# A change to a kernel

A Trainium2 kernel in raw Bass. Each change is traced through the code before it is run; then its result is given, and at the end why.

## The inputs

From the reference program:

~~~python
D_MODEL = 1024
BATCH = 1
SEQ = 1024
DEPTH = 1
DEC_BATCH = 8
DEC_SEQ = 4
PAST_LEN = 4096
PAGE_SIZE = 128
A_HEADS = 8
A_KDIM = 128
A_VDIM = D_MODEL // A_HEADS
A_KW = A_HEADS * A_KDIM
A_VW = A_HEADS * A_VDIM
A_CHUNK = 64
B_QHEADS = 16
B_KVHEADS = 2
B_HDIM = 64
B_GROUP = B_QHEADS // B_KVHEADS
B_QW = B_QHEADS * B_HDIM
B_KVW = B_KVHEADS * B_HDIM
WINDOW = 128
EPS = 1e-6
NEG = -1e30
SPLITS = (A_KW, A_KW, A_VW, A_VW, B_QW, B_KVW, B_KVW, B_QW, D_MODEL, D_MODEL)
IN_COLS = A_KW + A_KW + A_VW + A_VW + B_QW + B_KVW + B_KVW + B_QW + D_MODEL + D_MODEL
kernel_name = "hgrn2_swa_sink_gated_hybrid_step"
_drawn_inputs = setup_inputs
def setup_inputs(seed: int = 0) -> dict:
    key = jax.random.key(seed)
    ks = jax.random.split(key, 16)
    L = min(WINDOW, PAST_LEN)
    f32 = jnp.float32
    return {
        "x_prompt": jax.random.normal(ks[0], (BATCH, SEQ, D_MODEL), f32),
        "x_sample": jax.random.normal(ks[1], (DEC_BATCH, DEC_SEQ, D_MODEL), f32),
        "state_hgrn": 0.5 * jax.random.normal(ks[2], (DEPTH, DEC_BATCH, A_HEADS, A_KDIM, A_VDIM), f32),
        "cache_k": jax.random.normal(ks[3], (DEPTH, DEC_BATCH, L, B_KVHEADS, B_HDIM), f32),
        "cache_v": jax.random.normal(ks[4], (DEPTH, DEC_BATCH, L, B_KVHEADS, B_HDIM), f32),
        "norm_in": 1.0 + 0.02 * jax.random.normal(ks[5], (DEPTH, D_MODEL), f32),
        "w_in": jax.random.normal(ks[6], (DEPTH, D_MODEL, IN_COLS), f32) * D_MODEL ** -0.5,
        "lb_logits": 0.5 * jax.random.normal(ks[7], (DEPTH + 1, A_KW), f32),
        "a_gnorm": 1.0 + 0.02 * jax.random.normal(ks[8], (DEPTH, A_VDIM), f32),
        "b_sinks": 0.5 * jax.random.normal(ks[9], (DEPTH, B_QHEADS), f32),
        "w_pa": jax.random.normal(ks[10], (DEPTH, A_VW, D_MODEL), f32) * A_VW ** -0.5,
        "w_pb": jax.random.normal(ks[11], (DEPTH, B_QW, D_MODEL), f32) * B_QW ** -0.5,
        "w_out": jax.random.normal(ks[12], (DEPTH, D_MODEL, D_MODEL), f32) * D_MODEL ** -0.5,
        "norm_final": 1.0 + 0.02 * jax.random.normal(ks[13], (D_MODEL,), f32),
    }
def setup_inputs(seed=0):
    import zlib
    import numpy as np
    out = dict(_drawn_inputs(seed))
    spreads = {}
    factors = {'a_gnorm': 22.662, 'b_sinks': 200.0, 'norm_final': 20.54, 'w_pb': 4.859}
    for name, (base, spread) in spreads.items():
        noise = np.random.default_rng([zlib.crc32(name.encode()), seed]).standard_normal(out[name].shape)
        drawn = base * np.exp(spread * noise) if base else spread * noise
        out[name] = __import__('jax').numpy.asarray(drawn.astype(out[name].dtype))
    for name, factor in factors.items():
        out[name] = (out[name] * factor).astype(out[name].dtype)
    return out
~~~

## The kernel

This version passes the check below. Parts that the changes do not touch are left out, as marked.

~~~python
from contextlib import ExitStack
import concourse.bass as bass
from concourse import mybir
F32 = mybir.dt.float32
F32R = mybir.dt.float32r
I32 = mybir.dt.int32
ALU = mybir.AluOpType
ACT = mybir.ActivationFunctionType
P = 128
D = 1024
KT = D // P
SEQ = 1024
NB, DEC = 8, 4
NS = NB * DEC
T = SEQ + NS
NC = SEQ // P
SLOTS = 3
W = T // SLOTS
HEADS = 8
QH, HD = 16, 64
EPS = 1e-6
QU = 4
OFFSET = -1e33
CLAMP = 85.0
OFF = dict(q=0, f=1024, i=2048, z=3072, qb=4096, kb=5120, vb=5248, zb=5376, ga=6400, gb=7424)
class Steps:
    def __init__(self, order):
        self.base, self.names, self.now, total = {}, {}, {}, 0
        for phase, names, rounds, skip in order:
            assert len(set(names)) == len(names), phase
            self.base[phase], self.names[phase], self.now[phase] = total - skip, names, skip
            total += len(names) * rounds - skip
    def at(self, where, step):
        phase, i = where
        return i * len(self.names[phase]) + (self.base[phase] + self.names[phase].index(step) + 1)
    def tick(self, where, step):
        phase = where[0]
        want = self.names[phase][self.now[phase] % len(self.names[phase])]
        assert want == step, f"{phase}: {step} stands where {want} is due"
        self.now[phase] += 1
        return 1
class Blocks:
    def __init__(self, first, per, i):
        self.first, self.per, self.i = first, per, i
    def __call__(self, k):
        return (self.i * self.per + (self.first + k), (self.first + k) % 2,
                self.i * (self.per // 2) + (self.first + k) // 2)
def hybrid_step(nc, x_prompt, x_sample, state_hgrn, cache_k, cache_v, norm_in, w_in, lb_logits, a_gnorm,
# ... lines 49 to 65 left out
    act = Steps([
# ... lines 67 to 74 left out
        ("swa_l", exps + [f"pt{n}" for n in range(0, NC, 2)], 1, 0),
        ("swa_s", ["g0", "g1", "g2", "ct0", "es0_0", "es1_0"] + [f"p{u}" for u in range(4)] + ["pt", "g3", "g4", "g5"], 1, 0),
        ("gb", [f"g{n}" for n in range(6)], HEADS // 2 - 1, 0),
        ("split_b", tiles8("h"), 1, 0),
        ("split_m", tiles8("h"), 1, 0),
# ... lines 80 to 121 left out
    with ctx:
        def sb(name, shape, dt=F32, where=ctx):
            return where.enter_context(nc.sbuf_tensor(name, shape, dt))
        def sem(name):
            return ctx.enter_context(nc.semaphore(name))
        pj = [ctx.enter_context(nc.psum_tensor(f"pj{g}", [P, 512], F32)) for g in range(SLOTS)]
        ps_a, ps_b, ps_c, ps_d, ps_e = [ctx.enter_context(nc.psum_tensor(f"ps_{n}", [P, 512], F32)) for n in "abcde"]
# ... lines 129 to 171 left out
        S = sb("S", [P, NC, P], where=area)
        s0 = sb("s0", [P, NB, P], where=area)
        v_exp = sb("v_exp", [P, NB, P], where=area)
        E = sb("E", [P, NC + NB], where=area)
# ... lines 176 to 188 left out
        swa = ExitStack()
        zb = sb("zb", [P, T], where=swa)
        k_out = sb("k_out", [P, 2, P], where=swa)
        dist = sb("dist", [P, 2 * P], where=swa)
        bias = sb("bias", [P, 2, 2 * P], where=swa)
# ... lines 194 to 196 left out
        PT = sb("PT", [P, 3, 4, P], where=swa)
# ... lines 198 to 237 left out
        act_done, dve_done, pe_done, pool_done = sem("act_done"), sem("dve_done"), sem("pe_done"), sem("pool_done")
# ... lines 239 to 243 left out
        slopes_loaded, caches_loaded, bias_s_loaded = sem("slopes_loaded"), sem("caches_loaded"), sem("bias_s_loaded")
# ... lines 245 to 251 left out
        GA, KV, QZ, GB, PB = 33, 49, 50, 66, 74
# ... lines 253 to 270 left out
        block = ctx.enter_context(nc.Block())
        @block.sync
        def _(sp):
            def load(B, src, col):
                n, p, _ = B
                if not (isinstance(n, int) and n < 2):
                    sp.wait_ge(w_lo_ready, n - 1)
                for r in range(2):
                    sp.dma_start(w_raw[p][:, 4 * r:4 * r + 4, :], src[:, 4 * r:4 * r + 4, bass.ds(col, P)]).then_inc(w_loaded[p], 16)
            def token_rows(prompt, sample, t):
                return prompt[0, t * P:(t + 1) * P, :] if t < NC else sample.rearrange("b t d -> (b t) d")
            def load_tokens(t):
                sp.dma_start(x_t[t][0:tile_rows(t), :], token_rows(x_prompt, x_sample, t)).then_inc(x_loaded[t], 16)
            pro = Blocks(0, 1, 0)
            load_tokens(0)
            sp.dma_start(ident[:], c_ident).then_inc(consts_loaded, 16)
            sp.dma_start(rows[0:16, :], lb_logits.rearrange("l (h p) -> (l h) p", p=P)).then_inc(consts_loaded, 16)
            sp.dma_start(rows[16:17, :], a_gnorm).then_inc(consts_loaded, 16)
            sp.dma_start(g_row[:], norm_in.to_broadcast([P, D])).then_inc(g_loaded, 16)
            load_tokens(1)
            load(pro(0), w_in_v, OFF["f"])
            for t in range(2, NC + 1):
                load_tokens(t)
            load(pro(1), w_in_v, OFF["q"])
            load(pro(2), w_in_v, OFF["z"])
            sp.wait_ge(pe_done, pe.at(("pro", 0), f"xb{NC}"))
            sp.dma_start(causal[:], c_causal).then_inc(masks_loaded, 16)
            sp.dma_start(causal_s[:], c_causal_s).then_inc(masks_loaded, 16)
            sp.dma_start(batch_m[:], c_batch).then_inc(masks_loaded, 16)
            def head(i):
                B = head_blocks(i)
                now = now_of(i)
                if is_first(i):
                    sp.dma_start(s0[:], st_in[:, :, 0, :]).then_inc(s0_loaded, 16)
                load(B(0), w_in_v, i * P + OFF["i"])
                if is_last(i):
                    load(B(1), w_in_v, OFF["kb"])
                    load(B(2), w_in_v, OFF["ga"])
                    load(B(3), w_pa_v, 0)
                    load(B(4), w_in_v, OFF["ga"] + P)
                else:
                    load(B(1), w_in_v, i * P + (OFF["f"] + P))
                    load(B(2), w_in_v, i * P + (OFF["q"] + P))
                    load(B(3), w_in_v, i * P + (OFF["z"] + P))
                sp.wait_ge(dve_done, dve.at(now, "s8"))
                sp.dma_start(sp_out[:, bass.ds(i, 1), :], S[:, NC - 1:NC, :]).then_inc(sp_stored, 16)
                sp.wait_ge(dve_done, dve.at(now, "so1"))
                sp.dma_start(st_out[:, :, bass.ds(i, 1), :], s0[:].rearrange("p b (o v) -> p b o v", o=1)).then_inc(s0_stored, 16)
                if not is_last(i):
                    sp.wait_ge(s0_stored, i * 16 + 16)
                    sp.dma_start(s0[:].rearrange("p b (o v) -> p b o v", o=1), st_in[:, :, bass.ds(i + 1, 1), :]).then_inc(s0_loaded, 16)
            head(0)
            with nc.sync.Fori(1, HEADS - 1) as i:
                head(i)
            head(HEADS - 1)
            with nc.sync.Fori(1, HEADS - 1) as j:
                B = Blocks(GA, 2, j)
                load(B(1), w_pa_v, j * P)
                load(B(2), w_in_v, j * P + (OFF["ga"] + P))
            load(Blocks(GA, 2, HEADS - 1)(1), w_pa_v, (HEADS - 1) * P)
            load(Blocks(KV, 1, 0)(0), w_in_v, OFF["vb"])
            def load_pair(B, off, m):
                n, p, _ = B
                sp.wait_ge(w_lo_ready, n - 1)
                for r in range(2):
                    sp.dma_start(w_raw[p][:, :, r * HD:(r + 1) * HD],
                                 w_in_v[:, :, bass.ds(m * HD + (off + r * QH // 2 * HD), HD)]).then_inc(w_loaded[p], 16)
            qz = Blocks(QZ, 2, 0)
            load_pair(qz(0), OFF["qb"], 0)
            load_pair(qz(1), OFF["zb"], 0)
            sp.wait_ge(slot_done, SLOTS * KV)
            sp.dma_start(dist[:], c_dist).then_inc(slopes_loaded, 16)
            sp.dma_start(slopes[:], c_slopes[:, 0:QH]).then_inc(slopes_loaded, 16)
            sp.dma_start(pick[:], c_slopes[:, QH:QH + 8]).then_inc(slopes_loaded, 16)
            sp.dma_start(sinks[:], b_sinks.to_broadcast([P, QH])).then_inc(slopes_loaded, 16)
            for new, old in ((ck_sample, cache_k), (cv_sample, cache_v)):
                sp.dma_start(new[0, :, 0:P - DEC].rearrange("b t h d -> b (t h d)"),
                             old[0, :, DEC:P].rearrange("b t h d -> b (t h d)")).then_inc(caches_stored, 16)
            sp.wait_ge(act_done, act.at(("kv", 0), "ks"))
            sp.wait_ge(dve_done, dve.at(("kv", 0), "vt1"))
            sp.dma_start(ck_prompt[0, 0].rearrange("t h d -> t (h d)"), k_out[:, 0, :]).then_inc(caches_stored, 16)
            sp.dma_start(cv_prompt[0, 0].rearrange("t h d -> t (h d)"), v_tk[:, NC - 1, :]).then_inc(caches_stored, 16)
            for m in range(NB):
                rows_m = slice(DEC * m, DEC * (m + 1))
                sp.dma_start(ck_sample[0, m, P - DEC:P].rearrange("t h d -> t (h d)"), k_out[rows_m, 1, :]).then_inc(caches_stored, 16)
                sp.dma_start(cv_sample[0, m, P - DEC:P].rearrange("t h d -> t (h d)"), v_tk[rows_m, NC, :]).then_inc(caches_stored, 16)
            with nc.sync.Fori(0, HEADS - 1) as m:
                B = Blocks(QZ, 2, m)
                load_pair(B(2), OFF["qb"], m + 1)
                load_pair(B(3), OFF["zb"], m + 1)
            gb = Blocks(GB, 2, 0)
            load(gb(0), w_in_v, OFF["gb"])
            load(gb(1), w_in_v, OFF["gb"] + P)
            sp.wait_ge(pe_done, pe.at(("swa_l", 0), "t7"))
            sp.wait_ge(dve_done, dve.at(("swa_l", 0), "n15"))
            sp.dma_start(ck[:], cache_k[0].rearrange("b t h d -> t b (h d)")).then_inc(caches_loaded, 16)
            sp.dma_start(cv[:], cache_v[0].rearrange("b t h d -> t b (h d)")).then_inc(caches_loaded, 16)
            sp.dma_start(bias_s, c_bias_s).then_inc(bias_s_loaded, 16)
            def load_pb(B, col):
                n, p, _ = B
                sp.wait_ge(w_lo_ready, n - 1)
                for r in range(2):
                    sp.dma_start(w_raw[p][r * HD:(r + 1) * HD, :, :], w_pb_v[r, :, :, bass.ds(col, P)]).then_inc(w_loaded[p], 16)
            with nc.sync.Fori(0, 3) as j:
                B = Blocks(GB, 2, j)
                load(B(2), w_in_v, j * (2 * P) + (OFF["gb"] + 2 * P))
                load(B(3), w_in_v, j * (2 * P) + (OFF["gb"] + 3 * P))
            pb = Blocks(PB, 2, 0)
            load_pb(pb(0), 0)
            load_pb(pb(1), P)
            wo_chunks = [0, 1, 4, 2, 5, 3, 6, 7]
            def load_wo(n):
                if n == 0:
                    sp.wait_ge(dve_done, dve.at(("swa_s", 0), "h"))
                else:
                    sp.wait_ge(wo_lo_ready, n)
                sp.dma_start(wo_raw[:], w_out_v[:, :, bass.ds(wo_chunks[n] * P, P)]).then_inc(wo_loaded, 16)
            load_wo(0)
            for j in range(3):
                load_pb(Blocks(PB, 2, j)(2), (2 * j + 2) * P)
                load_pb(Blocks(PB, 2, j)(3), (2 * j + 3) * P)
                load_wo(2 * j + 1)
                load_wo(2 * j + 2)
            load_wo(7)
            sp.wait_ge(dve_done, dve.at(("split_m", 0), "l7"))
            sp.dma_start(g_fin[:], norm_final.rearrange("(o d) -> o d", o=1).to_broadcast([P, D])).then_inc(g_fin_loaded, 16)
            def load_x(t):
                r = P if t < NC else NS
                sp.dma_start(x_o[t % 3][0:r, :], token_rows(x_prompt, x_sample, t)).then_inc(xo_loaded[t % 3], 16)
            for t in range(3):
                load_x(t)
            for t in range(NC + 1):
                r = P if t < NC else NS
                sp.wait_ge(dve_done, dve.at(("out", 0), f"yn{t}"))
                sp.dma_start(token_rows(y_prompt, y_sample, t), y_o[t % 3][0:r, :]).then_inc(y_stored[t % 3], 16)
                if t + 3 < NC + 1:
                    load_x(t + 3)
            for n in range(3):
                sp.wait_ge(y_stored[n], 16 * 3)
            sp.wait_ge(sp_stored, 16 * HEADS)
            sp.wait_ge(s0_stored, 16 * HEADS)
            sp.wait_ge(caches_stored, 16 * (4 + 2 * NB))
        @block.gpsimd
        def _(g):
            def split_lo(B):
                n, p, _ = B
                g.wait_ge(w_hi_ready, n + 1)
                g.tensor_tensor(w_l[p][:], w_raw[p][:], w_h[p][:].bitcast(F32), ALU.subtract).then_inc(w_lo_ready, 1)
            pro = Blocks(0, 1, 0)
            g.memset(eps[:], EPS).then_inc(pool_done, pool.tick(("pro", 0), "eps"))
            for n in range(3):
                split_lo(pro(n))
            def head(i):
                B, now = head_blocks(i), now_of(i)
# ... lines 425 to 439 left out
            head(0)
            with nc.gpsimd.Fori(1, HEADS - 1) as i:
                head(i)
            head(HEADS - 1)
            with nc.gpsimd.Fori(1, HEADS) as j:
                B = Blocks(GA, 2, j)
# ... lines 446 to 449 left out
            with nc.gpsimd.Fori(0, HEADS - 1) as m:
                B = Blocks(QZ, 2, m)
                split_lo(B(4))
                split_lo(B(5))
            with nc.gpsimd.Fori(0, 4) as j:
                B = Blocks(GB, 2, j)
# ... lines 456 to 458 left out
            def wo_split_lo(n):
                c = wo_chunks[n]
                g.wait_ge(wo_hi_ready, n + 1)
                g.tensor_tensor(wo_at(c, 1), wo_raw[:], wo_at(c, 0).bitcast(F32), ALU.subtract).then_inc(wo_lo_ready, 1)
# ... lines 463 to 470 left out
        def _(a):
            pr = ("pro", 0)
            nc.scalar.preload_act_table_set("natural_log_exp_and_others")
            def split_hi(B):
                n, p, h = B
                a.wait_ge(w_loaded[p], h * 32 + 32)
                if not (isinstance(n, int) and n < 2):
                    a.wait_ge(slot_done, n * 3 - 3)
                a.activation(w_h[p][:], w_raw[p][:], ACT.Copy).then_inc(w_hi_ready, 1)
# ... lines 480 to 503 left out
            def sig(where, name, n_slot, g, out):
                a.wait_ge(slot_done, n_slot)
                a.activation(out[:, span(g)], pj[g][:, 0:W], ACT.Sigmoid).then_inc(act_done, act.tick(where, f"{name}{g}"))
            def copy(where, name, n_slot, g, out, scale=1.0):
                a.wait_ge(slot_done, n_slot)
                a.activation(out[:, span(g)], pj[g][:, 0:W], ACT.Copy, scale=scale).then_inc(act_done, act.tick(where, f"{name}{g}"))
            def log_f(where, i):
                nc.scalar.preload_act_table_set("natural_log_exp_and_others")
                a.wait_ge(act_done, act.at(where, "sf2"))
                a.activation(b[:], k[:], ACT.Ln, scale=oml[:, bass.ds(i, 1)], bias=lb[:, bass.ds(i, 1)]).then_inc(act_done, act.tick(where, "lnf"))
                nc.scalar.preload_act_table(ACT.Sigmoid)
# ... lines 515 to 536 left out
                def v_copy(g):
                    a.wait_ge(slot_done, B(0)[0] * 3 + (g + 1))
                    a.activation(vT[:, span(g)], pj[g][:, 0:W], ACT.Copy).then_inc(act_done, act.tick(now, f"v{g}"))
                def exp(name, need, out, src, scale=1.0):
                    a.wait_ge(dve_done, dve.at(prev, need))
                    a.activation(out, src, ACT.Exp, scale=scale).then_inc(act_done, act.tick(now, name))
# ... lines 543 to 563 left out
                def squares():
                    a.wait_ge(pe_done, pe.at(now, "o0"))
                    a.activation(vT[:, half(0)], ps_e[:], ACT.Square).then_inc(act_done, act.tick(now, "sq0"))
                    a.wait_ge(pe_done, pe.at(now, "o1"))
                    a.activation(vT[:, half(1)], ps_c[:], ACT.Square).then_inc(act_done, act.tick(now, "sq1"))
                    a.wait_ge(pe_done, pe.at(now, "os"))
                    a.activation(vT[:, SEQ:T], ps_d[:, 0:NS], ACT.Square).then_inc(act_done, act.tick(now, "sqs"))
# ... lines 571 to 604 left out
            head(0)
            with nc.scalar.Fori(1, HEADS - 1) as i:
                head(i)
            head(HEADS - 1)
            def split_rows(phase, src, hi):
                for n in range(KT):
                    a.activation(hi[:, n, :], src[:, n, :], ACT.Copy).then_inc(act_done, act.tick((phase, 0), f"h{n}"))
# ... lines 612 to 615 left out
            with nc.scalar.Fori(1, HEADS) as j:
                B = Blocks(GA, 2, j)
# ... lines 618 to 621 left out
                split_hi(B(2))
            qz, here = Blocks(QZ, 2, 0), ("kv", 0)
            split_hi(qz(0))
            a.wait_ge(dve_done, dve.at(("pa", HEADS - 1), "m2"))
            for g in range(SLOTS):
                copy(here, "v", 3 * KV + g + 1, g, zb)
            split_hi(qz(1))
            for g in range(SLOTS):
                copy(here, "q", 3 * QZ + g + 1, g, qT, HD ** -0.5)
# ... lines 631 to 637 left out
            a.activation(k_out[0:NS, 1, :].rearrange("p (h d) -> p h d", h=2), two_heads(ps_e[0:NS, 0:6 * HD]), ACT.Copy).then_inc(act_done, act.tick(here, "ks"))
            split_hi(qz(2))
            for g in range(SLOTS):
                sig(here, "sigz", 3 * (QZ + 1) + g + 1, g, zb)
            split_hi(qz(3))
            def pair(m):
                B, now = Blocks(QZ, 2, m), pair_of(m)
                last = is_last(m)
                nc.scalar.preload_act_table_set("natural_log_exp_and_others")
                for k in quarters:
                    for h in range(2):
                        a.wait_ge(dve_done, dve.at(now, f"nm{h}_{k}"))
                        a.activation(by_head(stat[:, 2, :], k)[:, h, :], by_head(stat[:, 1, :], k)[:, h, :], ACT.Exp,
                                     bias=sink_m[:, h:h + 1]).then_inc(act_done, act.tick(now, f"es{h}_{k}"))
                    for u in range(QU * k, QU * (k + 1)):
                        keys = slice(P if u < 2 else 0, 2 * P)
                        a.activation(scores[:, u, keys], scores[:, u, keys], ACT.Exp, bias=stat[:, 1, u:u + 1],
                                     accum_out=stat[:, 3, u:u + 1]).then_inc(act_done, act.tick(now, f"p{u}"))
                def queries(g):
                    if not last:
                        copy(now, "q", B(2)[0] * 3 + (g + 1), g, qT, HD ** -0.5)
                if not last:
                    a.wait_ge(pe_done, pe.at(now, "s7"))
                    a.wait_ge(dve_done, dve.at(now, "qs"))
                for g in range(2):
                    queries(g)
                for n in range(0, NC, 2):
                    if n == 2:
                        queries(2)
                        if not last:
                            split_hi(B(4))
                    a.wait_ge(pe_done, pe.at(now, f"t{n}"))
                    if n >= 3:
                        a.wait_ge(pe_done, pe.at(now, f"o{n - 3}"))
                    fill = slice(P if n == 0 else 0, 4 * P)
                    src = (ps_a, ps_b, ps_c)[n % 3]
                    a.activation(PT[:, n % 3, :, :].rearrange("p a q -> p (a q)")[:, fill], src[:, fill], ACT.Copy).then_inc(act_done, act.tick(now, f"pt{n}"))
                if not last:
                    nc.scalar.preload_act_table(ACT.Sigmoid)
                    a.wait_ge(dve_done, dve.at(now, "h1"))
                    for g in range(SLOTS):
                        sig(now, "sigz", B(3)[0] * 3 + (g + 1), g, zb)
                    split_hi(B(5))
            with nc.scalar.Fori(0, HEADS - 1) as m:
                pair(m)
            pair(HEADS - 1)
            here = ("swa_s", 0)
            def gate_b(where, step, B, at, g):
                a.wait_ge(slot_done, B[0] * 3 + (g + 1))
                a.activation(sgb[:, at, span(g)], pj[g][:, 0:W].rearrange("p (o t) -> p o t", o=1), ACT.Sigmoid)\
                 .then_inc(act_done, act.tick(where, step))
            gb = Blocks(GB, 2, 0)
            nc.scalar.preload_act_table(ACT.Sigmoid)
            a.wait_ge(dve_done, dve.at(("swa_l", 0), "h1"))
            a.wait_ge(caches_stored, 16 * (4 + 2 * NB))
            for g in range(SLOTS):
                gate_b(here, f"g{g}", gb(0), slice(0, 1), g)
            nc.scalar.preload_act_table_set("natural_log_exp_and_others")
            a.wait_ge(pe_done, pe.at(here, "ct0"))
            a.activation(ckT[:, 0:4, :], ps_a[:].rearrange("p (c v) -> p c v", c=4), ACT.Copy).then_inc(act_done, act.tick(here, "ct0"))
            split_hi(gb(2))
            for h in range(2):
                a.wait_ge(dve_done, dve.at(here, f"nm{h}_0"))
# ... lines 701 to 706 left out
            for g in range(SLOTS):
                gate_b(here, f"g{3 + g}", gb(1), slice(1, 2), g)
            split_hi(gb(3))
            a.wait_ge(dve_done, dve.at(here, "h"))
            with nc.scalar.Fori(1, 4) as j:
                B = Blocks(GB, 2, j)
                for m in range(2):
                    for g in range(SLOTS):
                        gate_b(("gb", j - 1), f"g{3 * m + g}", B(m), bass.ds(j * 2 + m, 1), g)
                    split_hi(B(2 + m))
            a.wait_ge(slot_done, 3 * PB)
            split_rows("split_b", hb, xn_h)
            wo_chunks = [0, 1, 4, 2, 5, 3, 6, 7]
            def wo_split_hi(n):
                a.wait_ge(wo_loaded, 16 * (n + 1))
                a.activation(wo_at(wo_chunks[n], 0), wo_raw[:], ACT.Copy).then_inc(wo_hi_ready, 1)
# ... lines 723 to 748 left out
        def _(t):
            pr = ("pro", 0)
            def slot(B, g, xh=xn_h, xl=xn_l):
                n, p, _ = B
                if g == 0:
                    t.wait_ge(w_hi_ready, n + 1)
                    t.wait_ge(w_lo_ready, n + 1)
                passes = ((w_h[p], xh), (w_h[p], xl), (w_l[p], xh))
                for kt in range(KT):
                    for m, (w, x) in enumerate(passes):
                        mm = nc.tensor.matmul(pj[g][:, 0:W], w[:, kt, :], x[:, kt, span(g)],
                                              start=(kt == 0 and m == 0), stop=(kt == KT - 1 and m == 2))
                mm.then_inc(slot_done, 1)
# ... lines 762 to 777 left out
            for n in range(NC + 1):
# ... lines 779 to 788 left out
                for g in range(SLOTS):
                    done = -(-(g + 1) * W // P) - 1
                    if n == min(done + 1, NC):
                        t.wait_ge(act_done, act.at(pr, f"hi_b{done}"))
                        t.wait_ge(dve_done, dve.at(pr, f"lo_b{done}"))
                        slot(pro(0), g)
            for g in range(SLOTS):
                t.wait_ge(act_done, act.at(pr, f"sf{g}"))
                slot(pro(1), g)
            for g in range(SLOTS):
                t.wait_ge(dve_done, dve.at(pr, f"q{g}"))
                slot(pro(2), g)
            def head(i):
                B, now = head_blocks(i), now_of(i)
                prev = prev_of(i)
                last = is_last(i)
                def turn(bank, at, src, cols, name):
                    for j, c in enumerate(cols):
                        r = P if c < NC else NS
                        mm = nc.tensor.transpose(bank[0:r, at + j * P:at + (j + 1) * P], src[:, c * P:c * P + r], ident[:, :])
                    mm.then_inc(pe_done, pe.tick(now, name))
                for g in range(SLOTS):
                    t.wait_ge(dve_done, dve.at(prev, f"z{g}"))
                    slot(B(0), g)
                t.wait_ge(act_done, act.at(now, "v2"))
                turn(ps_a, 0, vT, range(0, 4), "vt0")
                turn(ps_b, 0, vT, range(4, 8), "vt1")
                turn(ps_e, 0, vT, [NC], "vts")
                def gate_slot(k_block, name, by, g):
                    if last and k_block == 3:
                        return
                    step = f"k{g}b" if last and k_block == 2 else f"{name}{g}"
                    t.wait_ge(by[0], by[1].at(now, step))
                    slot(B(k_block), g)
                gate_slot(1, "v", (act_done, act), 0)
                t.wait_ge(dve_done, dve.at(now, "kD"))
# ... lines 825 to 882 left out
            head(0)
            with nc.tensor.Fori(1, HEADS - 1) as i:
                head(i)
            head(HEADS - 1)
            t.wait_ge(act_done, act.at(("last", 0), "sg2"))
            slots(Blocks(GA, 2, 0)(1), hl_h, hl_l, "split_a")
            with nc.tensor.Fori(1, HEADS) as j:
                B = Blocks(GA, 2, j)
                for g in range(SLOTS):
                    t.wait_ge(dve_done, dve.at(("pa", j - 1), f"m{g}"))
                    slot(B(0), g)
                for g in range(SLOTS):
                    t.wait_ge(act_done, act.at(("pa", j - 1), f"sg{g}"))
                    slot(B(1), g, hl_h, hl_l)
            qz, here = Blocks(QZ, 2, 0), ("kv", 0)
            for g in range(SLOTS):
                t.wait_ge(dve_done, dve.at(("pa", HEADS - 1), f"m{g}"))
                slot(Blocks(KV, 1, 0)(0), g)
            for g in range(SLOTS):
                t.wait_ge(act_done, act.at(here, f"v{g}"))
                slot(qz(0), g)
            for n, bank in enumerate((ps_a, ps_b)):
                for j in range(4):
                    c = 4 * n + j
                    mm = nc.tensor.transpose(bank[:, j * P:(j + 1) * P], zb[:, c * P:(c + 1) * P], ident[:, :])
                mm.then_inc(pe_done, pe.tick(here, f"vt{n}"))
            nc.tensor.transpose(ps_c[0:NS, 0:P], zb[:, SEQ:T], ident[:, :]).then_inc(pe_done, pe.tick(here, "vts"))
            for h in range(2):
                nc.tensor.transpose(ps_d[:, h * P:(h + 1) * P], kT[:, h, SEQ - P:SEQ], ident[:, :])
                mm = nc.tensor.transpose(ps_e[0:NS, h * P:(h + 1) * P], kT[:, h, SEQ:T], ident[:, :])
            mm.then_inc(pe_done, pe.tick(here, "kt"))
            for g in range(SLOTS):
                t.wait_ge(act_done, act.at(here, f"q{g}"))
                slot(qz(1), g)
            def pair(m):
                B, now = Blocks(QZ, 2, m), pair_of(m)
                prev = ("swa", m - 1)
                last = is_last(m)
                z_prev = lambda g: dve.at(prev, f"z{g}")
                t.wait_ge(dve_done, dve.at(prev, "h1"))
                for n in range(NC):
                    if n >= 4:
                        t.wait_ge(dve_done, dve.at(now, f"t{2 * (n - 4) + 1}"))
                    for h in range(2):
                        bank, o = score_bank(n, h)
                        lo = P if n == 0 else 0
                        mm = nc.tensor.matmul(bank[:, o + lo:o + 2 * P], qT[:, n * P:(n + 1) * P],
                                              kT[:, h, (n - 1) * P + lo:(n + 1) * P], start=True, stop=True)
                    mm.then_inc(pe_done, pe.tick(now, f"s{n}"))
                nxt = Blocks(GB, 2, 0)(0) if last else B(2)
                def next_slot(g):
                    t.wait_ge(dve_done, z_prev(g))
                    slot(nxt, g)
                for g in range(2):
                    next_slot(g)
                def turn(n):
                    bank = (ps_a, ps_b, ps_c)[n % 3]
                    t.wait_ge(dve_done, dve.at(now, f"n{2 * n + 1}"))
                    if n >= 3:
                        if n % 2:
                            t.wait_ge(act_done, act.at(now, f"pt{n - 3}"))
                        else:
                            t.wait_ge(dve_done, dve.at(now, f"pt{n - 3}"))
                    for h in range(2):
                        for w in range(1 if n == 0 else 0, 2):
                            o = (2 * h + w) * P
                            mm = nc.tensor.transpose(bank[:, o:o + P], scores[:, 2 * n + h, w * P:(w + 1) * P], ident[:, :])
                    mm.then_inc(pe_done, pe.tick(now, f"t{n}"))
                def out(n):
                    bank, o = (ps_d, ps_e)[n // 4], (n % 4) * P
                    if n % 2:
                        t.wait_ge(dve_done, dve.at(now, f"pt{n}"))
                    else:
                        t.wait_ge(act_done, act.at(now, f"pt{n}"))
                    for h in range(2):
                        rows_h = slice(h * HD, (h + 1) * HD)
                        for w in range(1 if n == 0 else 0, 2):
                            mm = nc.tensor.matmul(bank[rows_h, o:o + P], v_tk[:, n - 1 + w, rows_h], PT[:, n % 3, 2 * h + w, :],
                                                  start=(w == 0 or n == 0), stop=(w == 1))
                    mm.then_inc(pe_done, pe.tick(now, f"o{n}"))
                for n in range(3):
                    turn(n)
                next_slot(2)
                for n in range(NC):
                    out(n)
                    if n + 3 < NC:
                        turn(n + 3)
                if not last:
                    for g in range(SLOTS):
                        t.wait_ge(act_done, act.at(now, f"q{g}"))
                        slot(B(3), g)
            t.wait_ge(act_done, act.at(("kv", 0), "ks"))
            t.wait_ge(dve_done, dve.at(("kv", 0), "vt1"))
            with nc.tensor.Fori(0, HEADS - 1) as m:
                pair(m)
            pair(HEADS - 1)
            here, gb = ("swa_s", 0), Blocks(GB, 2, 0)
            t.wait_ge(caches_loaded, 32)
            t.wait_ge(dve_done, dve.at(("swa_l", 0), "h1"))
            for n, bank in enumerate((ps_a, ps_b)):
                for j in range(4):
                    mm = nc.tensor.transpose(bank[:, j * P:(j + 1) * P], ck[:, 4 * n + j, :], ident[:, :])
                mm.then_inc(pe_done, pe.tick(here, f"ct{n}"))
            t.wait_ge(act_done, act.at(here, "g0"))
            slot(gb(1), 0)
            t.wait_ge(act_done, act.at(here, "ct0"))
            t.wait_ge(dve_done, dve.at(here, "ct1"))
            for u in range(4):
                h, grp = u // 2, u % 2
                rows_h = slice(h * HD, (h + 1) * HD)
                bank, o = (ps_c, ps_d)[h], grp * 2 * P
                for j in range(4):
                    m = 4 * grp + j
                    q_m = q_s[rows_h, m, :, :].rearrange("p g t -> p (g t)")
                    nc.tensor.matmul(bank[32 * j:32 * j + 32, o:o + P], q_m, ckT[rows_h, m, :], start=True, stop=True)
                    mm = nc.tensor.matmul(bank[32 * j:32 * j + 32, o + P:o + P + NS], q_m, kT[rows_h, h, SEQ:T], start=True, stop=True)
                mm.then_inc(pe_done, pe.tick(here, f"s{u}"))
            for g in (1, 2):
                t.wait_ge(act_done, act.at(here, f"g{g}"))
                slot(gb(1), g)
            t.wait_ge(dve_done, dve.at(here, "n3"))
            for u in range(4):
                mm = nc.tensor.transpose(ps_a[:, u * P:(u + 1) * P], sc_s[:, u, 0:P], ident[:, :])
            mm.then_inc(pe_done, pe.tick(here, "pt"))
            for u in range(4):
                mm = nc.tensor.transpose(ps_b[0:NS, u * P:(u + 1) * P], sc_s[:, u, P:P + NS], ident[:, :])
            mm.then_inc(pe_done, pe.tick(here, "pn"))
            t.wait_ge(act_done, act.at(here, "pt"))
            t.wait_ge(dve_done, dve.at(here, "pn"))
            for u in range(4):
                h, grp = u // 2, u % 2
                rows_h = slice(h * HD, (h + 1) * HD)
                nc.tensor.matmul(ps_e[rows_h, grp * P:(grp + 1) * P], v_tk[0:NS, NC, rows_h], PT_n[:, u, :], start=True, stop=True)
                for j in range(4):
                    o = grp * P + 32 * j
                    mm = nc.tensor.matmul(ps_e[rows_h, o:o + 32], cv[:, 4 * grp + j, rows_h], PT_s[:, u, 32 * j:32 * j + 32],
                                          start=False, stop=True, skip_group_check=True)
            mm.then_inc(pe_done, pe.tick(here, "o"))
            with nc.tensor.Fori(1, 4) as j:
                B = Blocks(GB, 2, j)
                for m in range(2):
                    for g in range(SLOTS):
                        t.wait_ge(act_done, act.at(("gb", j - 1), f"g{3 * m + g}") - SLOTS)
                        slot(B(m), g)
            t.wait_ge(act_done, act.at(("gb", 2), "g5"))
            slots(Blocks(PB, 2, 0)(0), xn_h, xn_l, "split_b")
            for g in range(SLOTS):
                t.wait_ge(dve_done, dve.at(("pb", 0), f"g{g}"))
                slot(Blocks(PB, 2, 0)(1), g)
            with nc.tensor.Fori(1, 4) as j:
                B = Blocks(PB, 2, j)
                for m in range(2):
                    for g in range(SLOTS):
                        t.wait_ge(dve_done, dve.at(("pb", j), f"g{3 * m + g}") - 2 * SLOTS)
                        slot(B(m), g)
            here = ("out", 0)
            def token_tile(n, m, kt):
                r = tile_rows(n)
                cols = slice(n * P, n * P + r)
                passes = ((xn_h, 0), (xn_h, 1), (xn_l, 0))
                for i, (x, lo) in enumerate(passes):
                    mm = nc.tensor.matmul(bank_of(n, m)[0:r, :], x[:, kt, cols], wo_rhs(m, lo, kt),
                                          start=(kt == 0 and i == 0), stop=(kt == KT - 1 and i == 2))
                if kt == KT - 1:
                    mm.then_inc(pe_done, pe.tick(here, f"{'ab'[m]}{n}"))
            t.wait_ge(wo_lo_ready, 6)
            for kt in range(KT):
                t.wait_ge(dve_done, dve.at(("split_m", 0), f"l{kt}"))
                for n in range(4):
                    token_tile(n, 0, kt)
            t.wait_ge(wo_lo_ready, 8)
            for n in range(4):
# ... lines 1055 to 1062 left out
        def _(v):
# ... lines 1064 to 1110 left out
            def gated(where, name, g, out):
                v.wait_ge(act_done, act.at(where, f"{'sigq' if name == 'q' else 'sigz'}{g}"))
                tt(out[:, span(g)], out[:, span(g)], pj[g][:, 0:W], ALU.mult).then_inc(dve_done, dve.tick(where, f"{name}{g}"))
            def exponents_of(now, i):
                def need(steps, sem_, name):
                    v.wait_ge(sem_, steps.at(now, name))
                def done(name):
                    return dve.tick(now, name)
# ... lines 1119 to 1153 left out
                def need(steps, sem_, name):
                    v.wait_ge(sem_, steps.at(now, name))
                def done(name):
                    return dve.tick(now, name)
# ... lines 1158 to 1179 left out
                    if c % 4 == 0:
                        need(pe, pe_done, f"u{c // 4}")
                    if c == 0:
                        v.tensor_copy(S[:, 0, :], u).then_inc(dve_done, done("s1"))
                        continue
                    need(dve, dve_done, f"s{c}")
                    if c == NC - 1:
                        need(pe, pe_done, "ps")
                    if c == NC - 1 and not is_first(i):
                        v.wait_ge(sp_stored, i * 16)
                    v.scalar_tensor_tensor(out=S[:, c, :], in0=S[:, c - 1, :], scalar=E[:, c:c + 1], in1=u,
                                           op0=ALU.mult, op1=ALU.add).then_inc(dve_done, done(f"s{c + 1}"))
                if is_first(i):
                    v.wait_ge(masks_loaded, 48)
                for n, bank in enumerate((ps_a, ps_b)):
                    v.copy_predicated(att[:, 4 * n:4 * n + 4, :], causal[:].rearrange("p (o t) -> p o t", o=1).to_broadcast([P, 4, P]),
                                      bank[:].rearrange("p (c t) -> p c t", c=4)).then_inc(dve_done, done(f"att{n}"))
                v.copy_predicated(att_s[:], causal_s[:], ps_e[0:NS, 256:256 + NS]).then_inc(dve_done, done("atts"))
                def gate(name, squared, bank, cols, src):
                    need(act, act_done, squared)
                    v.scalar_tensor_tensor(out=ha[:, bass.ds(i, 1), cols], in0=bank[:, src].rearrange("p (o t) -> p o t", o=1), scalar=par[:, 16:17],
                                           in1=zs[:, cols].rearrange("p (o t) -> p o t", o=1), op0=ALU.mult, op1=ALU.mult).then_inc(dve_done, done(name))
                if not last:
                    exponents_of(now, i + 1)
                    gated(now, "q", 0, q)
                gate("gate0", "sq0", ps_e, half(0), slice(0, 512))
                gate("gate1", "sq1", ps_c, half(1), slice(0, 512))
                gate("gates", "sqs", ps_d, slice(SEQ, T), slice(0, NS))
                if not last:
                    gated(now, "q", 1, q)
                need(pool, pool_done, "s0e")
                for n, bank in enumerate((ps_a, ps_b)):
                    need(pe, pe_done, f"us{n}")
                    tt(s0[:, 4 * n:4 * n + 4, :], s0[:, 4 * n:4 * n + 4, :], bank[:].rearrange("p (b v) -> p b v", b=4), ALU.add).then_inc(dve_done, done(f"so{n}"))
                if last:
                    need(act, act_done, "fx")
                    tt(ha[:, i, :], ha[:, i, :], rs[:], ALU.mult).then_inc(dve_done, done("hal"))
                    return
                gated(now, "q", 2, q)
                for g in range(SLOTS):
                    gated(now, "z", g, zs)
            head(0)
            with nc.vector.Fori(1, HEADS - 1) as i:
                head(i)
            head(HEADS - 1)
            def split_rows(phase, src, hi, lo):
                for n in range(KT):
                    v.wait_ge(act_done, act.at((phase, 0), f"h{n}"))
                    tt(lo[:, n, :], src[:, n, :], hi[:, n, :].bitcast(F32), ALU.subtract).then_inc(dve_done, dve.tick((phase, 0), f"l{n}"))
            split_rows("split_a", ha, hl_h, hl_l)
            one = lambda a: a.rearrange("p (o t) -> p o t", o=1)
            def merge_a(B, j):
                gate = ("last", 0) if isinstance(j, int) else ("pa", j - 1)
                for g in range(SLOTS):
                    v.wait_ge(act_done, act.at(gate, f"sg{g}"))
                    v.wait_ge(slot_done, B(1)[0] * 3 + (g + 1))
                    tt(mg[:, bass.ds(j, 1), span(g)], one(sg[:, span(g)]), one(pj[g][:, 0:W]), ALU.mult).then_inc(dve_done, dve.tick(("pa", j), f"m{g}"))
            merge_a(Blocks(GA, 2, 0), 0)
            with nc.vector.Fori(1, HEADS) as j:
                merge_a(Blocks(GA, 2, j), j)
            here = ("kv", 0)
            v.wait_ge(slopes_loaded, 64)
            for h in range(2):
                v.tensor_tensor_reduce(out=bias[:, h, 0:8], in0=sinks[:, 8 * h:8 * h + 8], in1=pick[:], scale=1.0, scalar=0.0,
                                       op0=ALU.mult, op1=ALU.add, accum_out=sinks_s[:, h:h + 1]).then_inc(dve_done, dve.tick(here, f"sel{h}"))
            v.wait_ge(pe_done, pe.at(here, "vt1"))
            v.tensor_copy(v_tk[:, 4:8, :], ps_b[:].rearrange("p (c v) -> p c v", c=4)).then_inc(dve_done, dve.tick(here, "vt1"))
            for g in range(SLOTS):
                gated(here, "z", g, zb)
            def negate(now, k, new, old, sink, scores_next=len(quarters)):
                v.tensor_scalar(new(0), old(0), sink(0), -1.0, ALU.max, ALU.mult).then_inc(dve_done, dve.tick(now, f"nm0_{k}"))
                if scores_next < len(quarters):
                    v.wait_ge(pe_done, pe.at(now, f"s{2 * scores_next + 1}"))
                v.tensor_scalar(new(1), old(1), sink(1), -1.0, ALU.max, ALU.mult).then_inc(dve_done, dve.tick(now, f"nm1_{k}"))
            def normalise(now, k, st, first, last, target, keys):
                v.wait_ge(act_done, act.at(now, f"p{last - 1}"))
                tt(st[:, 3, first:last], st[:, 3, first:last], st[:, 2, first:last], ALU.add).then_inc(dve_done, dve.tick(now, f"dn{k}"))
                v.wait_ge(dve_done, dve.at(now, f"dn{k}"))
                v.reciprocal(st[:, 4, first:last], st[:, 3, first:last]).then_inc(dve_done, dve.tick(now, f"rd{k}"))
                v.wait_ge(dve_done, dve.at(now, f"rd{k}"))
                for u in range(first, last):
                    v.tensor_scalar(target[:, u, keys(u)], target[:, u, keys(u)], st[:, 4, u:u + 1], None, ALU.mult).then_inc(dve_done, dve.tick(now, f"n{u}"))
            def pair(m):
                now = pair_of(m)
                last = is_last(m)
                keys = lambda u: slice(P if u < 2 else 0, 2 * P)
                for h in range(2):
                    v.tensor_scalar(bias[:, h, :], dist[:], slopes[:, bass.ds(m + 8 * h, 1)], None, ALU.mult).then_inc(dve_done, dve.tick(now, f"b{h}"))
                def biased(u):
                    n, h = u // 2, u % 2
                    (bank, o), lo = score_bank(n, h), P if n == 0 else 0
                    v.tensor_tensor_reduce(out=scores[:, u, lo:2 * P], in0=bank[:, o + lo:o + 2 * P], in1=bias[:, h, lo:2 * P],
                                           scale=1.0, scalar=-3e38, op0=ALU.add, op1=ALU.max,
                                           accum_out=stat[:, 0, u:u + 1]).then_inc(dve_done, dve.tick(now, f"t{u}"))
                v.wait_ge(pe_done, pe.at(now, "s1"))
                v.tensor_copy(sink_m[:].rearrange("p (h m) -> p h m", h=2), sinks[:].rearrange("p (h m) -> p h m", h=2)[:, :, bass.ds(m, 1)])\
                 .then_inc(dve_done, dve.tick(now, "sk"))
                v.wait_ge(dve_done, dve.at(now, "b1"))
                v.tensor_copy(q_s[:, :, bass.ds(m, 1), :], qT[:, SEQ:T].rearrange("p (b o t) -> p b o t", b=NB, o=1)).then_inc(dve_done, dve.tick(now, "qs"))
                for k in quarters:
                    for u in range(QU * k, QU * (k + 1)):
                        biased(u)
                    v.wait_ge(dve_done, dve.at(now, f"t{QU * k + QU - 1}"))
                    negate(now, k, lambda h: by_head(stat[:, 1, :], k)[:, h, :], lambda h: by_head(stat[:, 0, :], k)[:, h, :],
                           lambda h: sink_m[:, h:h + 1], scores_next=k + 1)
                v.tensor_copy(z_s[:, bass.ds(m, 1), :], one(zb[:, SEQ:T])).then_inc(dve_done, dve.tick(now, "zs"))
                for k in quarters:
                    normalise(now, k, stat, QU * k, QU * (k + 1), scores, keys)
                for n in range(1, NC, 2):
                    v.wait_ge(pe_done, pe.at(now, f"t{n}"))
                    if n >= 3:
                        v.wait_ge(pe_done, pe.at(now, f"o{n - 3}"))
                    src = (ps_a, ps_b, ps_c)[n % 3]
                    v.tensor_copy(PT[:, n % 3, :, :].rearrange("p a q -> p (a q)"), src[:]).then_inc(dve_done, dve.tick(now, f"pt{n}"))
                for n, bank in enumerate((ps_d, ps_e)):
                    v.wait_ge(pe_done, pe.at(now, f"o{4 * n + 3}"))
                    tt(hb[:, bass.ds(m, 1), half(n)], one(bank[:]), one(zb[:, half(n)]), ALU.mult).then_inc(dve_done, dve.tick(now, f"h{n}"))
                if not last:
                    for g in range(SLOTS):
                        gated(now, "z", g, zb)
            with nc.vector.Fori(0, HEADS - 1) as m:
                pair(m)
            pair(HEADS - 1)
            here = ("swa_s", 0)
            v.wait_ge(pe_done, pe.at(here, "ct1"))
            v.tensor_copy(ckT[:, 4:8, :], ps_b[:].rearrange("p (c v) -> p c v", c=4)).then_inc(dve_done, dve.tick(here, "ct1"))
            v.wait_ge(bias_s_loaded, 16)
            for u in range(4):
                bank, o = (ps_c, ps_d)[u // 2], (u % 2) * 2 * P
                v.wait_ge(pe_done, pe.at(here, f"s{u | 1}"))
                v.tensor_tensor_reduce(out=sc_s[:, u, :], in0=bank[:, o:o + P + NS], in1=bias_s[:, u, :], scale=1.0, scalar=-3e38,
                                       op0=ALU.add, op1=ALU.max, accum_out=stat_s[:, 0, u:u + 1]).then_inc(dve_done, dve.tick(here, f"t{u}"))
            v.wait_ge(dve_done, dve.at(here, "t3"))
            negate(here, 0, lambda h: stat_s[:, 1, 2 * h:2 * h + 2], lambda h: stat_s[:, 0, 2 * h:2 * h + 2], lambda h: sinks_s[:, h:h + 1])
            normalise(here, 0, stat_s, 0, 4, sc_s, lambda u: slice(0, P + NS))
# ... lines 1315 to 1319 left out
            split_rows("split_b", hb, xn_h, xn_l)
            with nc.vector.Fori(0, 4) as j:
                B, now = Blocks(PB, 2, j), ("pb", j)
                for m in range(2):
# ... lines 1324 to 1343 left out
_INS = ["x_prompt", "x_sample", "state_hgrn", "cache_k", "cache_v", "norm_in", "w_in", "lb_logits", "a_gnorm",
        "b_sinks", "w_pa", "w_pb", "w_out", "norm_final"]
_CONSTS = ["c_ident", "c_causal", "c_causal_s", "c_batch", "c_dist", "c_slopes", "c_bias_s"]
_OUTS = [(1, 1024, 1024), (8, 4, 1024), (1, 1, 8, 128, 128), (1, 1, 128, 2, 64), (1, 1, 128, 2, 64),
         (1, 8, 8, 128, 128), (1, 8, 128, 2, 64), (1, 8, 128, 2, 64)]
def shape_constants():
    import numpy as np
    s, t = np.arange(P)[:, None], np.arange(P)[None, :]
    ss, st = np.arange(NS)[:, None], np.arange(NS)[None, :]
    dist = np.arange(P)[:, None] - (np.arange(2 * P)[None, :] - P)
    slopes = np.float32(2.0) ** (np.float32(-8.0) * np.arange(1, QH + 1, dtype=np.float32) / np.float32(QH))
    row = np.arange(P)
# ... lines 1356 to 1371 left out
def kernel(**inputs):
    import numpy as _np
    import concourse.bacc as _bacc
    from concourse import mybir as _mybir
    from concourse.bass_utils import run_bass_kernel_spmd as _run
    nc = _bacc.Bacc("TRN2", target_bir_lowering=False, num_devices=1)
    constants = shape_constants()
    arrays, args = {}, []
    for name, a in [(n, inputs[n]) for n in _INS] + [(n, constants[n]) for n in _CONSTS]:
        a = _np.ascontiguousarray(a)
        arrays[f"in_{name}_dram"] = a
        args.append(nc.dram_tensor(f"in_{name}_dram", a.shape, _mybir.dt.from_np(a.dtype), kind="ExternalInput").ap())
    for i, shape in enumerate(_OUTS):
        args.append(nc.dram_tensor(f"out_{i}_dram", shape, _mybir.dt.float32, kind="ExternalOutput").ap())
# ... lines 1386 to 1389 left out
~~~

## The check

Each version is built for the chip and then run in the instruction-level simulator with its race detector on. The run must end, and the outputs must be finite and agree with the reference within bounds. A version can fail by a data race, a semaphore race, a deadlock, NaN or inf, wrong values, a read of memory that it has not written, or a refusal by the build. The simulator fills memory that was never written with NaN and refuses most reads of bytes that still belong to an earlier tile.

## Change 1, to the kernel above

~~~diff
--- before.py
+++ after.py
@@ -343,6 +343,8 @@
             sp.dma_start(slopes[:], c_slopes[:, 0:QH]).then_inc(slopes_loaded, 16)
             sp.dma_start(pick[:], c_slopes[:, QH:QH + 8]).then_inc(slopes_loaded, 16)
             sp.dma_start(sinks[:], b_sinks.to_broadcast([P, QH])).then_inc(slopes_loaded, 16)
+            load_pair(qz(2), OFF["qb"], 1)
+            load_pair(qz(3), OFF["zb"], 1)
             for new, old in ((ck_sample, cache_k), (cv_sample, cache_v)):
                 sp.dma_start(new[0, :, 0:P - DEC].rearrange("b t h d -> b (t h d)"),
                              old[0, :, DEC:P].rearrange("b t h d -> b (t h d)")).then_inc(caches_stored, 16)
@@ -354,7 +356,7 @@
                 rows_m = slice(DEC * m, DEC * (m + 1))
                 sp.dma_start(ck_sample[0, m, P - DEC:P].rearrange("t h d -> t (h d)"), k_out[rows_m, 1, :]).then_inc(caches_stored, 16)
                 sp.dma_start(cv_sample[0, m, P - DEC:P].rearrange("t h d -> t (h d)"), v_tk[rows_m, NC, :]).then_inc(caches_stored, 16)
-            with nc.sync.Fori(0, HEADS - 1) as m:
+            with nc.sync.Fori(1, HEADS - 1) as m:
                 B = Blocks(QZ, 2, m)
                 load_pair(B(2), OFF["qb"], m + 1)
                 load_pair(B(3), OFF["zb"], m + 1)
@@ -977,14 +979,14 @@
                 pair(m)
             pair(HEADS - 1)
             here, gb = ("swa_s", 0), Blocks(GB, 2, 0)
+            t.wait_ge(act_done, act.at(here, "g0"))
+            slot(gb(1), 0)
             t.wait_ge(caches_loaded, 32)
             t.wait_ge(dve_done, dve.at(("swa_l", 0), "h1"))
             for n, bank in enumerate((ps_a, ps_b)):
                 for j in range(4):
                     mm = nc.tensor.transpose(bank[:, j * P:(j + 1) * P], ck[:, 4 * n + j, :], ident[:, :])
                 mm.then_inc(pe_done, pe.tick(here, f"ct{n}"))
-            t.wait_ge(act_done, act.at(here, "g0"))
-            slot(gb(1), 0)
             t.wait_ge(act_done, act.at(here, "ct0"))
             t.wait_ge(dve_done, dve.at(here, "ct1"))
             for u in range(4):
~~~

### Trace

1. The diff by hunk.
   - Sync queue, first hunk: adds `load_pair(qz(2), OFF["qb"], 1)` and `load_pair(qz(3), OFF["zb"], 1)` after the `sinks` load and before the cache copies. It touches `w_raw[0]`, `w_raw[1]`, `w_loaded`, `w_lo_ready`.
   - Sync queue, second hunk: the pair loop starts at 1 instead of 0.
   - Tensor queue: `wait g0` and `slot(gb(1), 0)` move ahead of the `caches_loaded` and `h1` waits and the `ct0`/`ct1` transposes. It touches `pj[0]`, `w_h[1]`, `w_l[1]`, `ps_a`, `ps_b`, `slot_done`, `pe_done`.

2. Block numbers. `Blocks(50, 2, 0)(2)` gives n=52, p=0, h=26; `(3)` gives n=53, p=1, h=26. The old trip m=0 gave the same numbers, with column argument m+1 = 1. The new loop gives n=54, h=27, column 2 at m=1; n=58, column 4 at m=3; n=64 and 65, column 7 at m=6. Blocks 52 to 65 are each loaded once, in the old order. `gb(0)` is then 66.

3. Is `w_raw[0]` free when block 52 lands? Its load waits for `w_lo_ready` 51, the lo split of block 50. `split_lo` first waits for `w_hi_ready` n+1, so the Scalar read of block 50 is over too. Block 53 waits for 52, which covers both readers of block 51. Those waits sit inside `load_pair` and moved with it.

4. Can increments of two blocks mix on `w_loaded[0]`? The Trainium skill's DMA page warns that two DMAs in flight on one semaphore can fill each other's count. The wait for block 50 is 25*32+32 = 832. Block 52 is issued only after `w_lo_ready` 51, which follows that wait. Its own pair brings the count to 864, the full value `split_hi(qz(2))` asks for. Parity 1 has 832 and 864 likewise.

5. Does the sync queue now stop on something behind it? Block 53 needs `split_hi(qz(1))`, which stands in the Scalar stream after the `v` copies and needs `slot_done` 150, blocks through 49, whose loads precede. Its `w_loaded[1]` 832 comes from `load_pair(qz(1))`, also earlier. Scalar reaches `caches_stored` only in `swa_s`. The Pool line splitting blocks 50 and 51 is left out; `slot(qz(1))` needs it anyway. On the printed lines no cycle forms.

6. The loads formerly followed the `ks` and `vt1` waits. Does anything lean on that? They write only `w_raw` and read only weights. The k_out and v_tk stores keep both waits directly before them, and `split_hi(qz(2))` still stands after `ks` in Scalar order. The reuse wait `16 * (4 + 2 * NB)` = 320 keeps its 20 DMAs: 2 copies, 2 prompt, 16 sample.

7. Tensor hunk: can `g0` complete before `ct0`? Scalar lists `g0, g1, g2, ct0`. `g0` waits for `swa_l` `h1`, `caches_stored` and `slot_done` 66*3+1 = 199. All three `gb(0)` slots are issued inside the last `pair`, two before `turn(0)` and one after `turn(2)`; `h1` needs `o7`, issued in that pair too. The stores precede the gb loads on the sync queue. Nothing there needs the transposes.

8. Are block 67's weights ready? At m=6 Scalar runs `split_hi(B(4))`, block 66, and `split_hi(B(5))`, block 67. The Pool loop runs `split_lo` for the same blocks. `load(gb(1))` waits for `w_lo_ready` 66 only. `slot` waits for 68 on both semaphores before reading `w_h[1]`, `w_l[1]`.

9. Is `pj[0]` free? Its last reader is `g0`, and that wait moved with the slot. `g1` and `g2` read other banks. The slot order on `slot_done` stays gb(0) 199 to 201, then 202; no other slot is crossed. `split_hi(gb(2))` waits 68*3-3 = 201 and writes `w_h[0]`, last used by gb(0), so an early 202 does not expose a reader. `xn_h` is rewritten only after `slot_done` 3*PB.

10. Transposes: `caches_loaded` 32 and `h1` stay directly before them. `slot` does not tick `pe`, so `ct0`, `ct1`, `s0` keep their order and values. `ps_a` and `ps_b` are guarded by `h1` as before: it follows all `pt` copies through `o7`. The later waits for `ct0` and `ct1` stay ahead of the score matmuls. `ckT` is written after those same PE ticks, now only later. `ck` and `bias_s` loads depend on `t7` and `n15`, both before the moved slot.

11. Weighing: the riskiest new access is the early DMA into `w_raw[1]` for block 53, closed by `sp.wait_ge(w_lo_ready, n - 1)` with value 52. The moved slot is closed by `g0` and its weight waits. The residue is the unprinted Pool order and allocation lines. The forecast is a pass.

Verdict before the run: it passes the check (chance of passing: 94 in 100).

### Result

The version failed with a data race.

~~~text
RaceCondition: Single-core race (core 0)
WRITE(bias) without proper synchronization with prior op WRITE(bias) which is DVE instruction #457, but this WRITE is only synchronized with DVE instructions through #456.
Prior Instruction I-6016 : DVE TENSOR_TENSOR_REDUCE wait:S[slopes_loaded]>=64 out=[dt.float32@bias_set:[[512, 128], [1, 8]], dt.float32@sinks_s_set:[[2, 128], [1, 1]]] in=[dt.float32@sinks_set:[[16, 128], [1, 8]], dt.float32@pick_set:[[8, 128], [1, 8]], 0, 1] isa_opcode=174 verify=True op_name=TENSOR_TENSOR_REDUCE rd1_en=True subdim=0 shape=CustomDveShape.TTSS imm2=0.0 row=1 perf_max=0 stateful=False 
Current Instruction I-6031 : DVE TensorScalarPtr out=[dt.float32@bias_set:[[512, 128], [1, 256]]] in=[dt.float32@dist_set:[[256, 128], [1, 256]], dt.float32@slopes_set:R[DVE_tmp_6034][[16, 128], [1, 1]]] op0=AluOpType.mult reverse0=False op1=AluOpType.bypass reverse1=False apply_transpose=False is_tensor_scalar_addr=False is_scalar_tensor_tensor=False is_tensor_tensor_scan=False negate_second_output=False  update:S[dve_done]++1
~~~

## Trying a fix

The prior instruction, with `slopes_loaded` 64, eight `bias` elements and `sinks_s` as outputs, is by shape and order `sel0`, DVE #457. The current one writes 256 elements of `bias`: `b0` of `pair(0)`. DVE is known complete only through #456. Before the change, the sync queue waited for `dve_done` `vt1` before loading block 52. That load's `w_loaded[0]` released `split_hi(qz(2))`, ahead of `sigz`, and `gated` then waited for `sigz` before `b0`, so the chain covered `sel0` and `sel1`. The added `load_pair(qz(2), ...)` stands before the `vt1` wait and cuts the chain; program order on DVE does not replace it. `b1` over `sel1` has the same gap. A repair needs a completion wait before both writes. On the Vector queue after the `vt1` copy, it covers both and leaves the loads early.

~~~diff
--- before.py
+++ after.py
@@ -1247,4 +1247,5 @@
             v.wait_ge(pe_done, pe.at(here, "vt1"))
             v.tensor_copy(v_tk[:, 4:8, :], ps_b[:].rearrange("p (c v) -> p c v", c=4)).then_inc(dve_done, dve.tick(here, "vt1"))
+            v.wait_ge(dve_done, dve.at(here, "vt1"))
             for g in range(SLOTS):
                 gated(here, "z", g, zb)
~~~

The new wait counts `sel0`, `sel1` and `vt1`, so both `bias` rows are settled before `b0` and `b1`. It adds no increment, so every later count stands, and it waits only on earlier DVE work whose inputs do not need `z0`, so no cycle forms. The remaining risk is another ordering that the old load carried to Scalar or Tensor; the printed `ks` and `vt1` waits cover `v_tk` and `ps_b`, leaving mainly the unprinted lines. Chance of passing: 90 in 100.

The patched version passed the check.

The pass bears out that the missing DVE order on `bias` was the fault; the patched version was not run on a chip. The wait cures it and keeps all three hunks. It also covers the `v_tk` copy, which `bias` does not need, so `z0` to `z2` can no longer be queued behind an unfinished copy. By the same reasoning the wait could stand just before the Vector `pair` loop, though no run tried it there. No run tested the Tensor hunk alone.

## Why change 1 failed

The deciding rule, that DVE queue order alone does not order two writes, comes from the message. The earlier chain was the only protection because Tensor's own `vt1` wait comes after `slot(qz(1), g)`, the slots that release `sigz`.

On a chip harm is unlikely. The Trainium skill's VectorE page found that one intervening DVE op removes the stale read after write, and five printed ops stand between `sel0` and `b0`. That this also holds for two writes is inferred.

The trace in hindsight. Step 6 went wrong. It asked "Does anything lean on that?" of the `ks` and `vt1` waits and answered "They write only `w_raw` and read only weights." That tests only the data of the moved DMAs, not the order their completion passes on. The step itself noted that `split_hi(qz(2))` stands after `ks`, but never asked what proof of `vt1` reached DVE.

No step visited the two printed pairs of `bias` writers, `sel0`/`sel1` and `b0`/`b1`. Between them the failing version has no DVE wait on `dve_done`, and PE `vt1` reaches back only to `m2`; the patched version adds that wait. Step 11 therefore ranked the wrong access as riskiest. The recounted numbers in steps 2 to 5 and 7 to 9 hold, and the Tensor hunk plays no part in the reported race.

To carry over. When a DMA issue moves ahead of a semaphore wait on its queue, follow its completion through each engine it releases, and check whether that chain was the only ordering between two accesses of the same bytes, at least one of them a write, even where both are on one engine, as the writes of `bias` are here.
